# A change to a kernel

A Trainium2 kernel in raw Bass. Each change is traced through the code before it is run; then its result is given, and at the end why.

## The inputs

From the reference program:

~~~python
D_MODEL = 1024
BATCH = 1
SEQ = 256
DEPTH = 1
HEAD_DIM = 64
H_SB = 6
H_MOBA = 5
H_DSA = 5
W_SB = H_SB * HEAD_DIM
W_MOBA = H_MOBA * HEAD_DIM
W_DSA = H_DSA * HEAD_DIM
MOBA_BLOCK = 256
MOBA_TOPK = 3
MOBA_Q_CHUNK = 64
DSA_TOPK_MAX = 256
IDX_HEADS = 8
IDX_DIM = 64
Q_BLOCK = 128
D_FF = -(-8 * D_MODEL // (3 * 256)) * 256
N_BRANCH = 3
D_IN = 3 * W_SB + 3 * W_MOBA + 3 * W_DSA + IDX_HEADS * IDX_DIM + IDX_DIM + IDX_HEADS + N_BRANCH * D_MODEL
RMS_EPS = 1e-6
NEG_BIG = -1e30
ALIBI_HEADS = H_MOBA + H_DSA
kernel_name = "hybrid_sb_moba_dsa_adaln_sandwich"
_drawn_inputs = setup_inputs
def setup_inputs(seed: int = 0) -> dict:
    key = jax.random.key(seed)
    ks = jax.random.split(key, 16)
    nrm = lambda k, shape, s: jax.random.normal(k, shape, jnp.float32) * s
    L, D = DEPTH, D_MODEL
    return {
        "x": nrm(ks[0], (BATCH, SEQ, D), 1.0),
        "c": nrm(ks[1], (BATCH, D), 1.0),
        "w_ada": nrm(ks[2], (L, D, 6 * D), 0.5 * D ** -0.5),
        "b_ada": nrm(ks[3], (L, 6 * D), 0.01),
        "g_pre_mix": 1.0 + nrm(ks[4], (L, D), 0.02),
        "g_post_mix": 1.0 + nrm(ks[5], (L, D), 0.02),
        "w_in": nrm(ks[6], (L, D, D_IN), D ** -0.5),
        "b_gate": nrm(ks[7], (L, N_BRANCH * D), 0.01),
        "w_proj_sb": nrm(ks[8], (L, W_SB, D), W_SB ** -0.5),
        "w_proj_moba": nrm(ks[9], (L, W_MOBA, D), W_MOBA ** -0.5),
        "w_proj_dsa": nrm(ks[10], (L, W_DSA, D), W_DSA ** -0.5),
        "w_o": nrm(ks[11], (L, D, D), D ** -0.5),
        "g_pre_ffn": 1.0 + nrm(ks[12], (L, D), 0.02),
        "g_post_ffn": 1.0 + nrm(ks[13], (L, D), 0.02),
        "w_up": nrm(ks[14], (L, D, 2 * D_FF), D ** -0.5),
        "w_down": nrm(ks[15], (L, D_FF, D), D_FF ** -0.5),
    }
def setup_inputs(seed=0):
    import zlib
    import numpy as np
    out = dict(_drawn_inputs(seed))
    spreads = {}
    factors = {'b_ada': 2.875,
     'g_pre_mix': 2.873,
     'g_post_mix': 8.0,
     'b_gate': 21.505,
     'g_pre_ffn': 22.579,
     'g_post_ffn': 33.176}
    for name, (base, spread) in spreads.items():
        noise = np.random.default_rng([zlib.crc32(name.encode()), seed]).standard_normal(out[name].shape)
        drawn = base * np.exp(spread * noise) if base else spread * noise
        out[name] = __import__('jax').numpy.asarray(drawn.astype(out[name].dtype))
    for name, factor in factors.items():
        out[name] = (out[name] * factor).astype(out[name].dtype)
    return out
~~~

## The kernel

This version passes the check below. Parts that the changes do not touch are left out, as marked.

~~~python
from contextlib import ExitStack
import concourse.bass as bass
from concourse import mybir
F32 = mybir.dt.float32
F32R = mybir.dt.float32r
ALU = mybir.AluOpType
ACT = mybir.ActivationFunctionType
AX_X = mybir.AxisListType.X
P = 128
D = 1024
KC = D // P
S = 256
TT = S // P
HD = 64
H_SB, H_MB, H_DS, H_IX = 6, 5, 5, 8
# ... lines 16 to 19 left out
SCALE = HD ** -0.5
MASKED = -1e30
TAKEN = -3e38
SLOPES = [2.0 ** (-8.0 * (i + 1) / (H_MB + H_DS)) for i in range(H_MB + H_DS)]
CAUSAL = 3 * P
BANK = 512
# ... lines 26 to 28 left out
T_QIX, T_KIX, T_QMB, T_KMB, T_QSB, T_KSB, T_QDS, T_KDS, T_END = 0, 4, 5, 8, 11, 14, 17, 20, 23
V_MB, V_SB, V_DS = 0, W_MB, W_MB + W_SB
GATE_BLOCKS = 3 * D // BANK
MIX_BLOCKS = [(O_KIX, HD + H_IX), (O_QIX, W_IX), (O_QMB, W_MB), (O_KMB, W_MB), (O_VMB, W_MB),
# ... lines 33 to 35 left out
PROJ_COLS = 256
N_PROJ = D // PROJ_COLS
B_PROJ = N_MIX
B_WO = B_PROJ + N_PROJ
B_FFN = B_WO + 2
# ... lines 41 to 44 left out
    def features(b, tile, cols, base=0):
# ... lines 46 to 64 left out
UNITS = mix_units()
N_UNITS = len(UNITS)
# ... lines 67 to 92 left out
SOFT_NO = {n: i for i, n in enumerate(n for n in range(N_HEADS) if HEADS[n][0] != "sb")}
SB_NO = {n: i for i, n in enumerate(n for n in range(N_HEADS) if HEADS[n][0] == "sb")}
# ... lines 95 to 97 left out
    return sum(1 for m in SB_NO if m < n)
def pieces_at():
    plan = {}
    for b in range(N_MIX):
        us = [n for n, u in enumerate(UNITS) if u[0] == b]
        for q in range(4):
# ... lines 104 to 113 stand in the diff
EARLY_GATES = SIGMOID_FROM - FIRST_GATE
# ... lines 115 to 124 stand in the diff
LOADS = {b: 1 for b in range(B_FFN)}
LOADS.update({b: 5 for b in range(B_PROJ, B_WO)})
def raw_arrivals():
    count, out = [0, 0], []
    for r, (kind, b, _) in enumerate(RAW):
        count[r % 2] += 16 * (1 if kind == "ada" else LOADS[b])
        out.append(count[r % 2])
# ... lines 132 to 138 stand in the diff
    with ctx:
        def sb(name, shape, dt=F32, scope=ctx):
            return scope.enter_context(nc.sbuf_tensor(name, shape, dt))
        def sem(name):
            return ctx.enter_context(nc.semaphore(name))
        raw = [sb(f"raw{i}", [P, KC * BANK]) for i in range(2)]
        whi = [sb(f"whi{i}", [P, KC * BANK], F32R) for i in range(2)]
        wlo = [sb(f"wlo{i}", [P, KC * BANK], F32R) for i in range(2)]
        xt = sb("xt", [P, TT, D])
        hhi = sb("hhi", [P, KC, S], F32R)
# ... lines 149 to 154 stand in the diff
        crep = sb("crep", [P, KC, 32])
        ccol = sb("ccol", [P, KC])
        csil = sb("csil", [P, KC])
        col = [sb(f"col{g}", [P, 16]) for g in range(3)]
        ssq = sb("ssq", [P, 8, 2])
        var, root_, rinv = (sb(name, [P, 8]) for name in ("var", "root", "rinv"))
        warm = sb("warm", [P, 1])
        mrow = sb("mrow", [P, 2, BANK])
        select = sb("select", [P, 4, P])
        mix = ExitStack()
        v = sb("v", [P, TT, D], scope=mix)
        qk = sb("qk", [P, 3 * KC, S], scope=mix)
# ... lines 167 to 190 left out
        ada_end = [sb(f"ada_end{i}", [P, KC * BANK], scope=start) for i in range(2)]
# ... lines 192 to 197 left out
        fsil = [sb(f"fsil{i}", [P, 2, S], scope=ffn) for i in range(2)]
        fhi = [sb(f"fhi{i}", [P, 2, S], F32R, scope=ffn) for i in range(2)]
        flo = [sb(f"flo{i}", [P, 2, S], F32R, scope=ffn) for i in range(2)]
        ffn.close()
        psum = ctx.enter_context(nc.psum_tensor("psum", [P, 8, BANK], F32))
        bank = [psum[:, i, :] for i in range(8)]
# ... lines 204 to 211 stand in the diff
        x_in, c_in, rows_in, stored = sem("x_in"), sem("c_in"), sem("rows_in"), sem("stored")
        rows_set, consts = sem("rows_set"), sem("consts")
        w_hi, w_lo = sem("w_hi"), sem("w_lo")
        units = sem("units")
        unit_read = sem("unit_read")
        gemv = sem("gemv")
        c_ready = sem("c_ready")
        act_step, dve_step = sem("act_step"), sem("dve_step")
        ss_ready, var_ready, sqrt_ready, xn_ready = sem("ss_ready"), sem("var_ready"), sem("sqrt_ready"), sem("xn_ready")
        x_turned, h_act, h_dve, h_hi, h_lo = sem("x_turned"), sem("h_act"), sem("h_dve"), sem("h_hi"), sem("h_lo")
        wix_turned, wix_ready, dve_scaled = sem("wix_turned"), sem("wix_ready"), sem("dve_scaled")
        m_ready, m_turned, col_ready, m_spread, gb_ready = (sem("m_ready"), sem("m_turned"), sem("col_ready"),
                                                           sem("m_spread"), sem("gb_ready"))
        bg_in, bg_turned, bg_ready = sem("bg_in"), sem("bg_turned"), sem("bg_ready")
        logits, relu_ready, score_added, score_masked, sel_ready = (sem("logits"), sem("relu_ready"),
                                                                   sem("score_added"), sem("score_masked"), sem("sel_ready"))
        z_ready, y_ready, max_ready, exp_ready, p_ready = sem("z_ready"), sem("y_ready"), sem("max_ready"), sem("exp_ready"), sem("p_ready")
        p_turned, pt_ready = sem("p_turned"), sem("pt_ready")
        ln_ready, sp_ready, sp_masked, sums, a_ready, a_masked = (sem("ln_ready"), sem("sp_ready"), sem("sp_masked"),
                                                                 sem("sums"), sem("a_ready"), sem("a_masked"))
        o_ready, o_hi, o_lo = sem("o_ready"), sem("o_hi"), sem("o_lo")
        sig_ready, gated, merged, m_hi, m_lo = sem("sig_ready"), sem("gated"), sem("merged"), sem("m_hi"), sem("m_lo")
        x_new = sem("x_new")
        up_done, down_done, silu_done, f_ready, f_hi, f_lo = (sem("up_done"), sem("down_done"), sem("silu_done"),
                                                             sem("f_ready"), sem("f_hi"), sem("f_lo"))
        d_hi, d_lo, up_hi, up_lo = sem("d_hi"), sem("d_lo"), sem("up_hi"), sem("up_lo")
        block = ctx.enter_context(nc.Block())
        x_dram = x.rearrange("b (t p) d -> p (b t) d", p=P)
        out_dram = out.rearrange("b (t p) d -> p (b t) d", p=P)
        ada_dram = w_ada.rearrange("l (p k) n -> p (l k) n", k=KC)
        in_dram = w_in.rearrange("l (k p) n -> p (l k) n", p=P)
# ... lines 243 to 248 stand in the diff
                return buf[:, 0:KC * n].rearrange("p (k n) -> p k n", n=n)
            if b < B_WO:
                return buf[:, 0:N_OCH * PROJ_COLS].rearrange("p (k n) -> p k n", n=PROJ_COLS)
            if b < B_FFN:
                return buf[:, :].rearrange("p (k n) -> p k n", n=D)
            return buf[:, :].rearrange("p (k n) -> p k n", n=BANK)
        def block_parts(b):
            if b < N_MIX or b >= B_FFN:
# ... lines 257 to 262 left out
        @block.sync
        def _(sp):
            sp.dma_start(ccol[:, :], c.rearrange("b (p k) -> p (b k)", k=KC)).then_inc(c_in, 16)
            for t in range(TT):
                sp.dma_start(xt[:, t, :], x_dram[:, t, :]).then_inc(x_in, 16)
            def load(r):
                kind, b, u = RAW[r]
                dst, arrived = raw[r % 2], raw_in[r % 2]
# ... lines 271 to 277 stand in the diff
                if kind == "ada":
                    sp.dma_start(dst[:, :].rearrange("p (k n) -> p k n", k=2),
                                 ada_dram[:, 2 * u:2 * u + 2, 4 * BANK * b:4 * BANK * (b + 1)]).then_inc(arrived, 16)
                elif b < N_MIX:
                    c0, n = MIX_BLOCKS[b]
                    sp.dma_start(block_view(dst, b), in_dram[:, :, c0:c0 + n]).then_inc(arrived, 16)
                elif b < B_WO:
                    c0 = PROJ_COLS * (b - B_PROJ)
                    view = block_view(dst, b)
                    cols = slice(c0, c0 + PROJ_COLS)
                    for w, k0, n, last in ((w_proj_sb, 0, 3, None), (w_proj_moba, 3, 2, 7), (w_proj_dsa, 5, 2, 8)):
                        sp.dma_start(view[:, k0:k0 + n, :],
                                     w[0, 0:n * P, cols].rearrange("(k p) n -> p k n", p=P)).then_inc(arrived, 16)
                        if last is not None:
                            sp.dma_start(view[0:HD, last, :], w[0, n * P:n * P + HD, cols]).then_inc(arrived, 16)
                else:
                    k0 = 4 * (b - B_WO)
                    sp.dma_start(block_view(dst, b), wo_dram[:, k0:k0 + 4, :]).then_inc(arrived, 16)
            def load_rows(g):
                if g == 0:
                    sp.wait_ge(rows_set, 2)
                else:
                    sp.wait_ge(m_ready, g)
                sp.dma_start(brow[0:P:32, :], b_ada[0, 4 * BANK * g:4 * BANK * (g + 1)].rearrange("(j n) -> j n", n=BANK)).then_inc(rows_in, 16)
                for w, j in GAIN_ROWS[g]:
                    sp.dma_start(grow[32 * j:32 * j + 33:32, :], w.rearrange("l (j n) -> (l j) n", j=2)).then_inc(rows_in, 16)
            GAIN_ROWS = [[(g_pre_mix, 2)], [(g_post_mix, 0)], [(g_pre_ffn, 0), (g_post_ffn, 2)]]
            sp.dma_start(bgr[:, :], b_gate.rearrange("l (k p) -> (l k) p", p=P)).then_inc(bg_in, 16)
# ... lines 306 to 318 stand in the diff
                    sp.wait_ge(w_hi, 4 * (B_WO + 1 + i))
                    sp.wait_ge(w_lo, 4 * (B_WO + 1 + i))
                else:
                    sp.wait_ge(up_hi, 4 * (i - 1))
                    sp.wait_ge(up_lo, 4 * (i - 1))
                for a in range(2):
                    sp.dma_start(view[:, :, a, :], up_dram[:, :, bass.ds(i * FSTEP + FF * a, FSTEP)]).then_inc(raw_in[slot], 16)
                if first:
                    sp.wait_ge(units, BLOCK_DONE[B_WO - 1])
                    sp.wait_ge(merged, KC)
                else:
                    sp.wait_ge(d_hi, i - 1)
                    sp.wait_ge(d_lo, i - 1)
                sp.dma_start(draw[slot][:, :, :], down_dram[:, bass.ds(2 * i, 2), :]).then_inc(down_in[slot], 16)
# ... lines 333 to 345 left out
        def _(pool):
# ... lines 347 to 354 left out
            pool.affine_select(out=ident[:, :], in_=ident[:, :], compare_op=ALU.not_equal, fill=1.0,
                               base=0, pattern=[[-1, P]], channel_multiplier=1).then_inc(consts, 1)
            pool.affine_select(out=tri[:, :], in_=tri[:, :], compare_op=ALU.is_ge, fill=0.0,
                               base=0, pattern=[[-1, P]], channel_multiplier=1).then_inc(consts, 1)
            pool.tensor_copy(dist[:, :], bufa[0][:, :].bitcast(mybir.dt.int32)).then_inc(consts, 1)
            pool.wait_ge(consts, 8)
            for c0 in (0, 2 * P):
                pool.affine_select(out=dist[:, c0:c0 + P], in_=dist[:, c0:c0 + P], compare_op=ALU.is_ge, fill=MASKED,
                                   base=0, pattern=[[-1, P]], channel_multiplier=1).then_inc(consts, 1)
            for u in range(N_UNITS):
                if u == LOGITS_LAST:
                    pool.wait_ge(score_added, TT * H_IX)
                    for c0 in (0, 2 * P):
                        pool.affine_select(out=score[:, c0:c0 + P], in_=score[:, c0:c0 + P], compare_op=ALU.is_ge, fill=MASKED,
                                           base=0, pattern=[[-1, P]], channel_multiplier=1).then_inc(score_masked, 1)
                if u in SECOND_AT and SECOND_AT[u] in SB_NO:
# ... lines 371 to 373 left out
                    for c0 in (0, 2 * P):
                        pool.affine_select(out=buft[n % 2][:, c0:c0 + P], in_=buft[n % 2][:, c0:c0 + P], compare_op=ALU.is_gt, fill=0.0,
                                           base=0, pattern=[[1, P]], channel_multiplier=-1).then_inc(a_masked, 1)
                if u in EXP_AT and EXP_AT[u] in SB_NO:
# ... lines 378 to 380 left out
                    for c0 in (0, 2 * P):
                        pool.affine_select(out=bufp[n % 2][:, c0:c0 + P], in_=bufp[n % 2][:, c0:c0 + P], compare_op=ALU.is_gt, fill=0.0,
                                           base=0, pattern=[[1, P]], channel_multiplier=-1).then_inc(sp_masked, 1)
# ... lines 384 to 391 left out
        def _(act):
# ... lines 393 to 397 left out
            def cut_hi(b, q):
                if q == 0:
                    r = RAW_OF_BLOCK[b]
                    act.wait_ge(raw_in[r % 2], RAW_ARRIVED[r])
# ... lines 402 to 405 left out
                act.activation(block_view(whi[b % 2], b)[0:p, k0:k1, :], block_view(raw[r % 2], b)[0:p, k0:k1, :],
                               ACT.Copy).then_inc(w_hi, 1)
            def square_sum(j, n, src, squares):
                act.activation(squares, src, ACT.Square, accum_out=ssq[:, j, n:n + 1]).then_inc(ss_ready, 1)
            def root(j):
                act.wait_ge(var_ready, j + 1)
# ... lines 412 to 427 stand in the diff
                    act.activation(hhi[:, 4 * half:4 * half + 4, tokens], hx[:, t, 4 * half:4 * half + 4, :],
                                   ACT.Copy).then_inc(h_hi, 1)
            def take_unit(u):
                b, what, c0, n, dest = UNITS[u]
                src = bank[B_UNIT + u % 2]
                act.wait_ge(units, u + 1)
                if what == "index keys and weights":
                    act.activation(qk[0:HD, dest, :], src[0:HD, 0:S], ACT.Copy)
                    act.activation(qk[HD:2 * HD, dest, :], src[0:HD, 0:S], ACT.Copy)
                    ins = act.activation(wixt[HD:n, :], src[HD:n, 0:S], ACT.Copy)
                elif what == "features":
                    scale = SCALE if T_QSB <= dest < T_KSB else 1.0
                    ins = act.activation(qk[0:n, dest, :], src[0:n, 0:S], ACT.Copy, scale=scale)
                elif what == "values":
                    ins = act.activation(v[:, dest[0], dest[1]:dest[1] + n], src[:, 0:n], ACT.Copy)
                else:
                    if u == FIRST_GATE:
                        act.wait_ge(bg_ready, 1)
                    ins = act.activation(gates[:, dest, :], src[:, 0:S], ACT.Sigmoid if u >= SIGMOID_FROM else ACT.Identity,
                                         bias=bgc[:, dest:dest + 1])
                ins.then_inc(unit_read, 1)
# ... lines 449 to 451 left out
            load_roots()
            act.wait_ge(x_in, 16 * TT)
            for t in range(TT):
                for n in range(2):
                    cols = slice(BANK * n, BANK * (n + 1))
# ... lines 457 to 471 stand in the diff
                    if h >= 2:
                        act.wait_ge(score_added, TT * (h - 1))
                    act.activation(bufp[h % 2][:, :], bank[B_Z + h % 3][:, 0:CAUSAL], ACT.Relu).then_inc(relu_ready, 1)
                if u in EXP_AT and EXP_AT[u] in SOFT_NO:
                    n = EXP_AT[u]
# ... lines 477 to 483 left out
                    for t, (c0, c1) in enumerate(((0, P), (P, CAUSAL))):
                        ins = act.activation(bufp[n % 2][:, c0:c1], bufa[n % 2][:, c0:c1], ACT.Exp,
                                             scale=SLOPES[2 * h + (branch == "ds")],
                                             bias=smax[:, n % 2, t:t + 1], accum_out=ssum[:, n % 2, t:t + 1])
# ... lines 488 to 551 left out
            def norm_y(k, t):
                j = 2 + 2 * t if k == 0 else 6 + t
                for n in range(2):
# ... lines 555 to 558 left out
                    square_sum(j, n, bank[B_Y[k][t] + n][:, :], squares[n])
                root(j)
            def norm_new_x(t):
                for n in range(2):
                    act.wait_ge(x_new, 2 * t + n + 1)
                    square_sum(3 + 2 * t, n, xt[:, t, BANK * n:BANK * (n + 1)], squares[n])
                root(3 + 2 * t)
            squares = [f[:, :, :].rearrange("p j n -> p (j n)") for f in fsil]
            for q in range(4):
                cut_up_hi(0, 1, q, True)
# ... lines 569 to 577 stand in the diff
                act.activation(fsil[slot][:, j, :], bank[2 * (1 - slot) + j][:, 0:S], ACT.Silu).then_inc(silu_done, 1)
            def f_part(i, slot, j):
                act.wait_ge(f_ready, 2 * i + j + 1)
                act.activation(fhi[slot][:, j, :], fsil[slot][:, j, :], ACT.Copy).then_inc(f_hi, 1)
            def step(i, slot, first, last):
                if not last:
# ... lines 584 to 604 left out
        def _(dve):
# ... lines 606 to 610 left out
            def cut_lo(b, q):
# ... lines 612 to 614 left out
                dve.tensor_tensor(block_view(wlo[b % 2], b)[0:p, k0:k1, :], block_view(raw[r % 2], b)[0:p, k0:k1, :],
                                  block_view(whi[b % 2], b)[0:p, k0:k1, :].bitcast(F32), ALU.subtract).then_inc(w_lo, 1)
            def inverse_root(j, meanwhile=lambda: None):
                v, r, t = var[:, j:j + 1], rinv[:, j:j + 1], root_[:, j:j + 1]
                dve.wait_ge(ss_ready, 2 * j + 1)
                then(dve.tensor_scalar(v, ssq[:, j, 0:1], 1.0 / D, EPS, ALU.mult, ALU.add))
                dve.wait_ge(ss_ready, 2 * j + 2)
                dve.scalar_tensor_tensor(v, ssq[:, j, 1:2], 1.0 / D, v, ALU.mult, ALU.add).then_inc(var_ready, 1)
                meanwhile()
                dve.wait_ge(sqrt_ready, j + 1)
                then(dve.reciprocal(r, t))
                then(dve.tensor_scalar(t, v, r, r, ALU.mult, ALU.mult))
                then(dve.tensor_scalar(t, t, -0.5, 1.5, ALU.mult, ALU.add))
# ... lines 628 to 649 stand in the diff
                lo, hi = mrow[0:HD, g % 2, :], mrow[HD:P, g % 2, :]
                if g == 0:
                    ins = dve.scalar_tensor_tensor(hi, hi, 1.0, grow[HD:P, :], ALU.add, ALU.mult)
                elif g == 1:
                    ins = dve.tensor_tensor(lo, lo, grow[0:HD, :], ALU.mult)
                else:
                    dve.scalar_tensor_tensor(lo, lo, 1.0, grow[0:HD, :], ALU.add, ALU.mult)
                    ins = dve.tensor_tensor(hi, hi, grow[HD:P, :], ALU.mult)
                then(ins)
                dve.sem_inc(m_ready, 1)
            def columns(g):
                dve.wait_ge(m_turned, g + 1)
                then(dve.tensor_copy(col[g][:, :].rearrange("p (j c) -> p j c", j=4),
                                     bank[B_ROWS[g]][:, :].rearrange("p (c j r) -> p j c r", c=4, j=4)[:, :, :, 0]))
                dve.sem_inc(col_ready, 1)
            then(dve.memset(select[:, :, :], 0.0))
            for j in range(4):
                ins = dve.memset(select[32 * j:32 * j + 1, j, :], 1.0)
            then(ins)
            dve.wait_ge(c_ready, 1)
            dve.tensor_copy(crep[:, :, :], csil[:, :, None].to_broadcast([P, KC, 32])).then_inc(c_ready, 1)
            for t in range(TT):
                inverse_root(t)
            dve.wait_ge(consts, 7)
            for t in range(TT):
# ... lines 675 to 686 stand in the diff
                for b, q in PIECES_AT.get(u, []):
                    cut_lo(b, q)
                if u == 3:
                    dve.wait_ge(wix_turned, 1)
                    then(dve.tensor_copy(wix[:, :, :], bank[B_ADA][:, 0:TT * H_IX].rearrange("p (t h) -> p t h", t=TT)))
                    dve.sem_inc(wix_ready, 1)
                if u in LOGITS_AT:
                    h = LOGITS_AT[u]
                    dve.wait_ge(relu_ready, h + 1)
                    if h:
                        dve.wait_ge(score_added, TT * h)
                    for t, (c0, c1) in enumerate(((0, P), (P, CAUSAL))):
                        w = wix[:, t, h:h + 1]
                        if h == 0:
                            ins = dve.tensor_scalar(score[:, c0:c1], bufp[0][:, c0:c1], w, 0.0, ALU.mult, ALU.add)
                        else:
                            ins = dve.scalar_tensor_tensor(score[:, c0:c1], bufp[h % 2][:, c0:c1], w, score[:, c0:c1],
# ... lines 704 to 711 left out
                if u in NORM_AT and NORM_AT[u] in SOFT_NO:
# ... lines 713 to 716 left out
                    for t, (c0, c1) in enumerate(((0, P), (P, CAUSAL))):
                        ins = dve.tensor_scalar(bufp[n % 2][:, c0:c1], bufp[n % 2][:, c0:c1], ssum[:, n % 2, t:t + 1], None, ALU.mult)
# ... lines 719 to 730 left out
                if u in SCORES_AT and SCORES_AT[u] in SOFT_NO:
# ... lines 732 to 740 left out
                    for t, (c0, c1) in enumerate(((0, P), (P, CAUSAL))):
                        ins = dve.reduce_max(smax[:, n % 2, t:t + 1], bufa[n % 2][:, c0:c1], AX_X)
                    then(ins)
                    dve.tensor_scalar(smax[:, n % 2, :], smax[:, n % 2, :], -slope, None, ALU.mult).then_inc(max_ready, 1)
                if u in ROUND_AT:
# ... lines 746 to 750 left out
                    for t, c0, c1 in halves:
                        ins = dve.max(top8[:, t, :], src[:, c0:c1])
                    then(ins)
                    for t, c0, c1 in halves:
                        ins = dve.match_replace(work[:, c0:c1], top8[:, t, :], src[:, c0:c1], TAKEN)
# ... lines 756 to 787 left out
            def add_residual(k, t):
                j = 2 + 2 * t if k == 0 else 6 + t
                halves = [slice(BANK * n, BANK * (n + 1)) for n in range(2)]
                def gain(n):
                    dve.wait_ge(ss_ready, 2 * j + n + 1)
                    ins = dve.tensor_tensor(xn[:, t, halves[n]], bank[B_Y[k][t] + n][:, :], gb[k + 1][:, halves[n]], ALU.mult)
# ... lines 794 to 798 left out
                for n in range(2):
                    dve.wait_ge(dve_scaled, 2 * (2 * k + t) + n + 1)
                    dve.scalar_tensor_tensor(xt[:, t, halves[n]], xn[:, t, halves[n]], rinv[:, j:j + 1], xt[:, t, halves[n]],
                                             ALU.mult, ALU.add).then_inc(x_new, 1)
            def cut_up_lo(i, slot, q):
                dve.wait_ge(up_hi, 4 * i + q + 1)
                dve.tensor_tensor(block_view(wlo[slot], B_FFN)[:, 2 * q:2 * q + 2, :], block_view(raw[slot], B_FFN)[:, 2 * q:2 * q + 2, :],
                                  block_view(whi[slot], B_FFN)[:, 2 * q:2 * q + 2, :].bitcast(F32), ALU.subtract).then_inc(up_lo, 1)
            def cut_down_lo(i, slot):
                dve.wait_ge(d_hi, i + 1)
                dve.tensor_tensor(dlo[slot][:, :, :], draw[slot][:, :, :], dhi[slot][:, :, :].bitcast(F32), ALU.subtract).then_inc(d_lo, 1)
            for q in range(4):
                cut_up_lo(0, 1, q)
# ... lines 812 to 821 stand in the diff
                dve.tensor_tensor(fsil[slot][:, j, :], bank[2 * (1 - slot) + j][:, S:2 * S], fsil[slot][:, j, :], ALU.mult).then_inc(f_ready, 1)
            def f_rest(i, slot, j):
                dve.wait_ge(f_hi, 2 * i + j + 1)
                dve.tensor_tensor(flo[slot][:, j, :], fsil[slot][:, j, :], fhi[slot][:, j, :].bitcast(F32), ALU.subtract).then_inc(f_lo, 1)
            def step(i, slot, last):
# ... lines 827 to 844 left out
            for t in range(TT):
                add_residual(1, t)
        @block.tensor
        def _(pe):
            def three(dst, a, b, first, last):
# ... lines 850 to 874 stand in the diff
                    mm = pe.transpose(bank[B_ROWS[g]][:, P * n:P * (n + 1)], mrow[:, g % 2, P * n:P * (n + 1)], ident[:, :])
                mm.then_inc(m_turned, 1)
            def spread_rows(g):
                if g == 1:
                    pe.wait_ge(o_lo, N_HEADS)
                else:
                    pe.wait_ge(gb_ready, 2)
                for n in range(2):
                    j = n if g == 1 else 2 + n
                    pe.matmul(bank[6 + n][:, :], select[:, j, :], mrow[:, g % 2, :], start=True, stop=True).then_inc(m_spread, 1)
# ... lines 885 to 893 stand in the diff
                if u >= 2:
                    pe.wait_ge(unit_read, u - 1)
                w = [block_view(x[b % 2], b)[:, :, c0:c0 + n] for x in (whi, wlo)]
                for k in range(KC):
# ... lines 898 to 906 stand in the diff
                    else:
                        t = dest[0]
                        mm = three(bank[B_UNIT + u % 2][:, 0:n], [x[:, k, P * t:P * (t + 1)] for x in (hhi, hlo)],
                                   [x[:, k, :] for x in w], k == 0, k == KC - 1)
                mm.then_inc(units, 1)
            def query_major(dst, q, k, p0):
                pe.matmul(dst[:, 0:P], q[p0:p0 + HD, 0:P], k[p0:p0 + HD, 0:P], start=True, stop=True)
                return pe.matmul(dst[:, P:CAUSAL], q[p0:p0 + HD, P:S], k[p0:p0 + HD, :], start=True, stop=True)
            def key_major(dst, q, k, p0):
                pe.matmul(dst[:, 0:S], k[p0:p0 + HD, 0:P], q[p0:p0 + HD, :], start=True, stop=False, skip_group_check=True)
                return pe.matmul(dst[:, S:CAUSAL], k[p0:p0 + HD, P:S], q[p0:p0 + HD, P:S], start=False, stop=True,
# ... lines 918 to 928 left out
            def second(n):
# ... lines 930 to 935 left out
                else:
# ... lines 937 to 940 left out
                    for c in range(3):
                        mm = pe.transpose(bank[B_T][:, P * c:P * (c + 1)], bufp[n % 2][:, P * TURNED[c]:P * (TURNED[c] + 1)], ident[:, :])
                    mm.then_inc(p_turned, 1)
            def output(n):
# ... lines 945 to 952 left out
                dst, cols = bank[B_O + n % 2][p0:p0 + HD, :], slice(v0 + HD * h, v0 + HD * (h + 1))
                pe.matmul(dst[:, 0:S], v[:, 0, cols], a[:, 0:S], start=True, stop=False, skip_group_check=True)
                pe.matmul(dst[:, P:S], v[:, 1, cols], a[:, S:CAUSAL], start=False, stop=True, skip_group_check=True).then_inc(o_ready, 1)
            pe.wait_ge(consts, 7)
            for t in range(TT):
                turn_x(0, t)
# ... lines 959 to 966 stand in the diff
                if u == 2:
                    pe.wait_ge(unit_read, 1)
                    pe.wait_ge(m_ready, 1)
                    for t in range(TT):
                        mm = pe.transpose(bank[B_ADA][:, H_IX * t:H_IX * (t + 1)], wixt[HD:HD + H_IX, P * t:P * (t + 1)],
# ... lines 972 to 978 stand in the diff
                    h = LOGITS_AT[u]
                    if h == 0:
                        pe.wait_ge(unit_read, 5)
                        pe.wait_ge(bg_ready, 1)
                    if h >= 3:
                        pe.wait_ge(relu_ready, h - 2)
                    query_major(bank[B_Z + h % 3], qk[:, T_QIX + h // 2, :], qk[:, T_KIX, :], HD * (h % 2)).then_inc(logits, 1)
# ... lines 986 to 991 left out
            for f in range(KC):
                b = B_PROJ + f // 2
                if f % 2 == 0:
                    pe.wait_ge(w_hi, 4 * (b + 1))
                    pe.wait_ge(w_lo, 4 * (b + 1))
                if f == 0:
                    pe.wait_ge(o_hi, N_HEADS)
                    pe.wait_ge(o_lo, N_HEADS)
                if f < 2:
                    pe.wait_ge(unit_read, N_UNITS)
                else:
                    pe.wait_ge(gated, 3 * (f - 1))
                w = [block_view(x[b % 2], b)[:, :, P * (f % 2):P * (f % 2 + 1)] for x in (whi, wlo)]
                for i, branch in enumerate(("sb", "mb", "ds")):
                    for c, ch in enumerate(BRANCH_CHUNKS[branch]):
                        rows_ = P if ch < FULL_OCH else HD
                        mm = three(bank[2 * i + f % 2][:, 0:S], [x[0:rows_, ch, :] for x in w],
                                   [ohi[0:rows_, ch, :], olo[0:rows_, ch, :]], c == 0, c == 2)
                mm.then_inc(units, 1)
                if f in SPREAD_AT:
                    spread_rows(SPREAD_AT[f])
            def out_part(t, half, n, kk):
                b, k = B_WO + half, 4 * half + kk
                return three(bank[B_Y[0][t] + n][:, :], [x[:, k, P * t:P * (t + 1)] for x in (hhi, hlo)],
                             [block_view(x[b % 2], b)[:, kk, BANK * n:BANK * (n + 1)] for x in (whi, wlo)],
                             k == 0, k == KC - 1)
            pe.wait_ge(gb_ready, 4)
            for t in range(TT):
                if t == 1:
                    pe.wait_ge(gated, 3 * KC)
                for kk in range(4):
# ... lines 1023 to 1026 left out
                    for n in range(2):
                        mm = out_part(t, 0, n, kk)
# ... lines 1029 to 1032 left out
            for t in range(TT):
                for n in range(2):
                    for kk in range(4):
                        mm = out_part(t, 1, n, kk)
# ... lines 1037 to 1039 left out
            def up_tile(i, slot, j, first):
                dst = bank[2 * (1 - slot) + j]
                for a in range(2):
                    for k in range(KC):
# ... lines 1044 to 1046 left out
                        mm = three(dst[:, S * a:S * (a + 1)], w, [hhi[:, k, :], hlo[:, k, :]], k == 0, k == KC - 1)
# ... lines 1048 to 1055 left out
            def down_part(i, slot, t, n, first, last):
                for j in range(2):
                    mm = three(bank[B_Y[1][t] + n][:, :], [x[:, j, P * t:P * (t + 1)] for x in (fhi[slot], flo[slot])],
# ... lines 1059 to 1088 left out
TURNED = (0, 1, 2)
# ... lines 1090 to 1092 left out
def kernel(**inputs):
# ... lines 1094 to 1099 left out
    for name in _INS:
        a = _np.ascontiguousarray(inputs[name])
        arrays[f"in_{name}_dram"] = a
        args.append(nc.dram_tensor(f"in_{name}_dram", a.shape, _mybir.dt.from_np(a.dtype), kind="ExternalInput").ap())
    for i, (shape, dtype) in enumerate(_OUTS):
        dt = _mybir.dt.from_np(_np.dtype(dtype))
        args.append(nc.dram_tensor(f"out_{i}_dram", shape, dt, kind="ExternalOutput").ap())
# ... lines 1107 to 1109 left out
~~~

## The check

Each version is built for the chip and then run in the instruction-level simulator with its race detector on. The run must end, and the outputs must be finite and agree with the reference within bounds. A version can fail by a data race, a semaphore race, a deadlock, NaN or inf, wrong values, a read of memory that it has not written, or a refusal by the build. The simulator fills memory that was never written with NaN and refuses most reads of bytes that still belong to an earlier tile.

## Change 1, to the kernel above

~~~diff
--- before.py
+++ after.py
@@ -104,10 +104,16 @@
             plan.setdefault(us[q * len(us) // 4], []).append((b + 1, q))
     return plan
 PIECES_AT = pieces_at()
-ADA_AFTER = dict(zip((2, 4, 6, 8, 10, 11, 13, 15), ((g, u) for g in (1, 2) for u in range(4))))
+ADA_PARTS = 2 * KC
+ADA_USE = [5 + 3 * n for n in range(KC)]
+ADA_USE += [31 + (N_UNITS - 4 - 31) * n // (KC - 1) for n in range(KC)]
+ADA_AT = {u: n for n, u in enumerate(ADA_USE)}
+ADA_LOAD_AT = {1: 0}
+ADA_LOAD_AT.update({u + 1: n + 1 for n, u in enumerate(ADA_USE[:-1])})
+GEMV_DONE = [4, 4 + KC, 4 + 2 * KC]
+ROWS_AT = {ADA_USE[g * KC - 1] + 1: g for g in (1, 2)}
 SPREAD_AT = {1: 1, 3: 2}
-ADA_AT = {min(n for n, x in enumerate(UNITS) if x[0] == b): gu for b, gu in ADA_AFTER.items()}
-ROWS_AT = {u + 1: g for u, (g, part) in ADA_AT.items() if part == 3}
+ROWS_LOAD_AFTER = {2: 1, 13: 2}
 TURN_AT = {u + 1: g for u, g in ROWS_AT.items()}
 COLUMNS_AT = {u + 1: g for u, g in TURN_AT.items()}
 SIGMOID_FROM = max(EXP_AT) + 4
@@ -115,10 +121,7 @@
 SIGMOID_BATCHES = 3
 def raw_uses():
     uses = [("ada", 0, u) for u in range(2)]
-    for b in range(B_FFN):
-        uses.append(("block", b, 0))
-        if b in ADA_AFTER:
-            uses.append(("ada", *ADA_AFTER[b]))
+    uses += [("block", b, 0) for b in range(B_FFN)]
     return uses
 RAW = raw_uses()
 N_RAW = len(RAW)
@@ -132,7 +135,6 @@
     return out, count
 RAW_ARRIVED, RAW_COUNT = raw_arrivals()
 RAW_OF_BLOCK = {b: r for r, (kind, b, _) in enumerate(RAW) if kind == "block"}
-RAW_OF_ADA = {(g, u): r for r, (kind, g, u) in enumerate(RAW) if kind == "ada"}
 def decoder_layer(nc, x, c, w_ada, b_ada, g_pre_mix, g_post_mix, w_in, b_gate, w_proj_sb,
                   w_proj_moba, w_proj_dsa, w_o, g_pre_ffn, g_post_ffn, w_up, w_down, out):
     ctx = ExitStack()
@@ -149,6 +151,7 @@
         hlo = sb("hlo", [P, KC, S], F32R)
         xn = sb("xn", [P, TT, D])
         hx = xn[:, :, :].rearrange("p t (k n) -> p t k n", n=P)
+        ada_part = xn[:, :, :].rearrange("p t n -> p (t n)")
         diag = [xn[:, t, D - P:D] for t in range(TT)]
         h32 = xn[:, :, :].rearrange("p t (k n) -> p (t k) n", n=S)
         ident = sb("ident", [P, P])
@@ -204,8 +207,9 @@
         B_UNIT, B_Z, B_T, B_ADA, B_O = 0, 2, 4, 5, 6
         B_ROWS = (7, B_ADA, B_ADA)
         B_Y = ((6, 0), (4, 6))
-        B_TURNED = ((0, 2), (2, 4))
+        B_TURNED = (2, 4)
         ada_in = [sem(f"ada_in{i}") for i in range(2)]
+        part_in = sem("part_in")
         raw_in = [sem(f"raw_in{i}") for i in range(2)]
         down_in = [sem(f"down_in{i}") for i in range(2)]
         pool_step = sem("pool_step")
@@ -243,6 +247,8 @@
         up_dram = w_up.rearrange("l (k p) n -> p (l k) n", p=P)
         down_dram = w_down.rearrange("l (k p) n -> p (l k) n", p=P)
         wo_dram = w_o.rearrange("l (k p) n -> p (l k) n", p=P)
+        def turned(c):
+            return bank[c // 2][:, S * (c % 2):S * (c % 2 + 1)]
         def block_view(buf, b):
             if b < N_MIX:
                 n = MIX_BLOCKS[b][1]
@@ -271,7 +277,7 @@
                 if r >= 2:
                     before, b0, u0 = RAW[r - 2]
                     if before == "ada":
-                        sp.wait_ge(gemv, 4 * b0 + u0 + 1)
+                        sp.wait_ge(gemv, u0 + 1)
                     else:
                         sp.wait_ge(w_hi, 4 * (b0 + 1))
                         sp.wait_ge(w_lo, 4 * (b0 + 1))
@@ -306,13 +312,14 @@
             load(0)
             load(1)
             for i in range(2):
-                sp.dma_start(ada_end[i][:, :].rearrange("p (k n) -> p k n", k=2),
-                             ada_dram[:, 4 + 2 * i:6 + 2 * i, 0:4 * BANK]).then_inc(ada_in[i], 16)
+                for kk in range(2):
+                    k = 4 + 2 * i + kk
+                    sp.dma_start(ada_end[i][:, 4 * BANK * kk:4 * BANK * (kk + 1)], ada_dram[:, k, 0:4 * BANK]).then_inc(ada_in[i], 16)
             load_rows(0)
             for r in range(2, N_RAW):
                 load(r)
-                if RAW[r][0] == "ada" and RAW[r][2] == 1:
-                    load_rows(RAW[r][1])
+                if RAW[r][1] in ROWS_LOAD_AFTER:
+                    load_rows(ROWS_LOAD_AFTER[RAW[r][1]])
             def load_step(i, slot, first):
                 view = block_view(raw[slot], B_FFN).rearrange("p k (a n) -> p k a n", a=2)
                 if first:
@@ -412,16 +419,14 @@
                 act.activation(root_[:, j:j + 1], var[:, j:j + 1], ACT.Sqrt).then_inc(sqrt_ready, 1)
             def load_roots():
                 act.activation(warm[:, :], crep[:, 0, 0:1], ACT.Sqrt, scale=0.0, bias=1.0)
-            def modulate(k, t):
-                shift, gain = (col[0][:, 0:8], col[0][:, 8:16]) if k == 0 else (col[1][:, 8:16], col[2][:, 0:8])
-                base = B_TURNED[k][t]
-                j = 2 * k + t
+            def modulate(t):
+                j = TT + t
                 act.wait_ge(x_turned, 2 * j + 1)
-                act.wait_ge(col_ready, 1 if k == 0 else 3)
+                act.wait_ge(col_ready, 3)
                 tokens = slice(P * t, P * (t + 1))
                 for c in range(4):
-                    ins = act.activation(hx[:, t, c, :], bank[base][:, P * c:P * (c + 1)], ACT.Identity,
-                                         bias=shift[:, c:c + 1], scale=gain[:, c:c + 1])
+                    ins = act.activation(hx[:, t, c, :], bank[B_TURNED[t]][:, P * c:P * (c + 1)], ACT.Identity,
+                                         bias=col[1][:, 8 + c:9 + c], scale=col[2][:, c:c + 1])
                 ins.then_inc(h_act, 1)
                 for half, ready in enumerate((h_act, h_dve)):
                     act.wait_ge(ready, j + 1)
@@ -457,15 +462,30 @@
                     square_sum(t, n, xt[:, t, cols], xn[:, t, cols])
             for t in range(TT):
                 root(t)
+            act.preload_act_table_set("natural_log_exp_and_others")
             for q in range(4):
                 cut_hi(0, q)
-            for t in range(TT):
-                modulate(0, t)
-            act.preload_act_table_set("natural_log_exp_and_others")
+            act.wait_ge(x_turned, 2 * TT)
+            act.wait_ge(col_ready, 1)
+            for pair in range(4):
+                if pair % 2 == 0:
+                    for c in (2 * pair, 2 * pair + 1):
+                        ins = act.activation(h32[:, c, :], turned(c), ACT.Identity, bias=col[0][:, c:c + 1],
+                                             scale=col[0][:, 8 + c:9 + c])
+                    ins.then_inc(h_act, 1)
+                act.wait_ge(h_dve if pair % 2 else h_act, pair // 2 + 1)
+                act.activation(hhi[:, 2 * pair:2 * pair + 2, :], h32[:, 2 * pair:2 * pair + 2, :], ACT.Copy).then_inc(h_hi, 1)
             for u in range(N_UNITS):
                 for b, q in PIECES_AT.get(u, []):
                     cut_hi(b, q)
                 take_unit(u)
+                if u in ADA_LOAD_AT:
+                    n = ADA_LOAD_AT[u]
+                    if n == 0:
+                        act.wait_ge(h_lo, 4)
+                    else:
+                        act.wait_ge(gemv, 4 + n)
+                    act.dma_start(ada_part, ada_dram[:, n % KC, 4 * BANK * (1 + n // KC):4 * BANK * (2 + n // KC)]).then_inc(part_in, 16)
                 if u in LOGITS_AT:
                     h = LOGITS_AT[u]
                     act.wait_ge(logits, h + 1)
@@ -569,9 +589,9 @@
             norm_y(0, 0)
             norm_new_x(0)
             norm_y(0, 1)
-            modulate(1, 0)
+            modulate(0)
             norm_new_x(1)
-            modulate(1, 1)
+            modulate(1)
             cut_down_hi(0, 1, True)
             def silu_tile(i, slot, j):
                 act.wait_ge(up_done, 2 * i + j + 1)
@@ -628,22 +648,20 @@
                 then(dve.tensor_scalar(r, r, t, None, ALU.mult))
             def spread_root(j, t):
                 dve.tensor_scalar(diag[t], ident[:, :], rinv[:, j:j + 1], None, ALU.mult).then_inc(xn_ready, 1)
-            def modulate(k, t):
-                shift, gain = (col[0][:, 0:8], col[0][:, 8:16]) if k == 0 else (col[1][:, 8:16], col[2][:, 0:8])
-                base = B_TURNED[k][t]
-                j = 2 * k + t
+            def modulate(t):
+                j = TT + t
                 dve.wait_ge(x_turned, 2 * j + 2)
                 tokens = slice(P * t, P * (t + 1))
                 for c in range(4, 8):
-                    ins = dve.tensor_scalar(hx[:, t, c, :], bank[base + 1][:, P * (c - 4):P * (c - 3)], gain[:, c:c + 1],
-                                            shift[:, c:c + 1], ALU.mult, ALU.add)
+                    ins = dve.tensor_scalar(hx[:, t, c, :], bank[B_TURNED[t] + 1][:, P * (c - 4):P * (c - 3)], col[2][:, c:c + 1],
+                                            col[1][:, 8 + c:9 + c], ALU.mult, ALU.add)
                 ins.then_inc(h_dve, 1)
                 for half in range(2):
                     dve.wait_ge(h_hi, 2 * j + half + 1)
                     dve.tensor_tensor(hlo[:, 4 * half:4 * half + 4, tokens], hx[:, t, 4 * half:4 * half + 4, :],
                                       hhi[:, 4 * half:4 * half + 4, tokens].bitcast(F32), ALU.subtract).then_inc(h_lo, 1)
             def rows(g):
-                dve.wait_ge(gemv, 4 * (g + 1))
+                dve.wait_ge(gemv, GEMV_DONE[g])
                 dve.wait_ge(rows_in, (32, 64, 112)[g])
                 m = mrow[:, g % 2, :]
                 then(dve.tensor_tensor(m, bank[B_ADA][:, :], brow[:, :], ALU.add))
@@ -675,12 +693,20 @@
                 spread_root(t, t)
             dve.wait_ge(bg_turned, 1)
             dve.tensor_copy(bgc[:, :], bank[4][:, 0:3 * KC]).then_inc(bg_ready, 1)
+            rows(0)
             for q in range(4):
                 cut_lo(0, q)
-            rows(0)
             columns(0)
-            for t in range(TT):
-                modulate(0, t)
+            dve.wait_ge(x_turned, 2 * TT)
+            for pair in range(4):
+                if pair % 2 == 0:
+                    for c in (2 * pair + 2, 2 * pair + 3):
+                        ins = dve.tensor_scalar(h32[:, c, :], turned(c), col[0][:, 8 + c:9 + c], col[0][:, c:c + 1],
+                                                ALU.mult, ALU.add)
+                    ins.then_inc(h_dve, 1)
+                dve.wait_ge(h_hi, pair + 1)
+                dve.tensor_tensor(hlo[:, 2 * pair:2 * pair + 2, :], h32[:, 2 * pair:2 * pair + 2, :],
+                                  hhi[:, 2 * pair:2 * pair + 2, :].bitcast(F32), ALU.subtract).then_inc(h_lo, 1)
             def reach(n):
                 return dsel if HEADS[n][0] == "ds" else dist
             for u in range(N_UNITS):
@@ -812,10 +838,10 @@
             for t in range(TT):
                 add_residual(0, t)
                 if t:
-                    modulate(1, t - 1)
+                    modulate(t - 1)
                 inverse_root(3 + 2 * t)
                 spread_root(3 + 2 * t, t)
-            modulate(1, TT - 1)
+            modulate(TT - 1)
             cut_down_lo(0, 1)
             def f_tile(i, slot, j):
                 dve.wait_ge(silu_done, 2 * i + j + 1)
@@ -850,25 +876,28 @@
                 pe.matmul(dst, a[0], b[0], start=first, stop=False)
                 pe.matmul(dst, a[0], b[1], start=False, stop=False)
                 return pe.matmul(dst, a[1], b[0], start=False, stop=last)
-            def products(g, u):
-                if u == 0 and g:
+            def product(k, w):
+                for j in range(4):
+                    mm = pe.matmul(bank[B_ADA][32 * j:32 * j + 32, :], crep[:, k, :], w[:, BANK * j:BANK * (j + 1)],
+                                   start=k == 0, stop=k == KC - 1, tile_position=(0, 32 * j))
+                return mm
+            def first_products():
+                for u in range(4):
+                    if u < 2:
+                        pe.wait_ge(raw_in[u], RAW_ARRIVED[u])
+                    for kk in range(2):
+                        if u >= 2:
+                            pe.wait_ge(ada_in[u - 2], 16 * (kk + 1))
+                        buf = raw[u] if u < 2 else ada_end[u - 2]
+                        mm = product(2 * u + kk, buf[:, 4 * BANK * kk:4 * BANK * (kk + 1)])
+                    mm.then_inc(gemv, 1)
+            def later_product(n):
+                if n == 0:
                     pe.wait_ge(wix_ready, 1)
-                    if g == 2:
-                        pe.wait_ge(col_ready, g)
-                if g == 0 and u >= 2:
-                    pe.wait_ge(ada_in[u - 2], 16)
-                    buf = ada_end[u - 2]
-                else:
-                    r = RAW_OF_ADA[(g, u)]
-                    pe.wait_ge(raw_in[r % 2], RAW_ARRIVED[r])
-                    buf = raw[r % 2]
-                w = buf[:, :].rearrange("p (k n) -> p k n", k=2)
-                for kk in range(2):
-                    k = 2 * u + kk
-                    for j in range(4):
-                        mm = pe.matmul(bank[B_ADA][32 * j:32 * j + 32, :], crep[:, k, :], w[:, kk, BANK * j:BANK * (j + 1)],
-                                       start=k == 0, stop=k == KC - 1, tile_position=(0, 32 * j))
-                mm.then_inc(gemv, 1)
+                elif n == KC:
+                    pe.wait_ge(col_ready, 2)
+                pe.wait_ge(part_in, 16 * (n + 1))
+                product(n % KC, ada_part).then_inc(gemv, 1)
             def turn_rows(g):
                 pe.wait_ge(m_ready, g + 1)
                 for n in range(4):
@@ -885,9 +914,12 @@
             def turn_x(k, t):
                 pe.wait_ge(xn_ready, 2 * k + t + 1)
                 for half in range(2):
-                    for c in range(4):
-                        c0 = P * (4 * half + c)
-                        mm = pe.matmul(bank[B_TURNED[k][t] + half][:, P * c:P * (c + 1)], xt[:, t, c0:c0 + P], diag[t], start=True, stop=True)
+                    for c in range(4 * half, 4 * half + 4):
+                        if k == 0:
+                            dst = turned(c)[:, P * t:P * (t + 1)]
+                        else:
+                            dst = bank[B_TURNED[t] + half][:, P * (c % 4):P * (c % 4 + 1)]
+                        mm = pe.matmul(dst, xt[:, t, P * c:P * (c + 1)], diag[t], start=True, stop=True)
                     mm.then_inc(x_turned, 1)
             def unit(u):
                 b, what, c0, n, dest = UNITS[u]
@@ -898,9 +930,9 @@
                     if k % 2 == 0 and (u == 0 or UNITS[u - 1][0] != b):
                         pe.wait_ge(w_hi, 4 * b + k // 2 + 1)
                         pe.wait_ge(w_lo, 4 * b + k // 2 + 1)
-                    if u == 0 and k % 4 == 0:
-                        pe.wait_ge(h_hi, 2 + k // 4 + 1)
-                        pe.wait_ge(h_lo, 2 + k // 4 + 1)
+                    if u == 0 and k % 2 == 0:
+                        pe.wait_ge(h_hi, k // 2 + 1)
+                        pe.wait_ge(h_lo, k // 2 + 1)
                     if what != "values":
                         mm = three(bank[B_UNIT + u % 2][0:n, 0:S], [x[:, k, :] for x in w], [hhi[:, k, :], hlo[:, k, :]],
                                    k == 0, k == KC - 1)
@@ -959,8 +991,7 @@
             pe.wait_ge(bg_in, 16)
             pe.transpose(bank[4][:, 0:3 * KC], bgr[:, :], ident[0:3 * KC, 0:3 * KC]).then_inc(bg_turned, 1)
             pe.wait_ge(c_ready, 2)
-            for u in range(4):
-                products(0, u)
+            first_products()
             turn_rows(0)
             for u in range(N_UNITS):
                 unit(u)
@@ -972,7 +1003,7 @@
                                           ident[HD:HD + H_IX, HD:HD + H_IX])
                     mm.then_inc(wix_turned, 1)
                 if u in ADA_AT:
-                    products(*ADA_AT[u])
+                    later_product(ADA_AT[u])
                 if u in TURN_AT:
                     turn_rows(TURN_AT[u])
                 if u in LOGITS_AT:
~~~

### Trace

1. Hunks in order.
 - Schedule: `ADA_PARTS`, `ADA_USE`, `ADA_AT`, `ADA_LOAD_AT`, `GEMV_DONE`, `ROWS_AT`, `ROWS_LOAD_AFTER`.
 - `raw_uses`: only two "ada" entries remain, followed by the blocks. `RAW_OF_ADA` goes.
 - `ada_part` is a flat view of `xn`, [P, 2048]. `B_TURNED` shrinks, `part_in` is a new semaphore, and `turned(c)` covers banks 0 to 3.
 - SP: the gemv wait becomes `u0 + 1`. Each `ada_end[i]` is loaded by two DMAs on `ada_in[i]`. `load_rows` follows blocks 2 and 13.
 - ACT: `modulate(t)` serves only the second norm. The first norm works in pairs on `h32`. ACT issues the `ada_part` DMAs.
 - DVE: the same split, `rows(0)` moves before `cut_lo`, and gemv thresholds change.
 - PE: `first_products`, `later_product`, a new `turn_x` destination, and `unit(0)` waits per pair.

2. Schedule. The feature tiles give 23 units, the values 6 and the gates 24, so `N_UNITS` is 53. `ADA_USE` is 5, 8, ..., 26, then 31, 33, 36, 38, 41, 43, 46, 49. All are distinct. Loads sit at 1, 6, 9, ..., 27, 32, ..., 47. `ROWS_AT` is {27: 1, 50: 2}, turns are at 28 and 51, columns at 29 and 52. All lie inside the loop.

3. Raw slots. Entries are ada 0, ada 1, then block b at r = b+2, so slot b%2 agrees with `whi[b % 2]`. `load(2)` overwrites `raw[0]` after gemv 1, and `load(3)` overwrites `raw[1]` after gemv 2. With 17 mix blocks, four projections and two `w_o` blocks, the last is block 22 in slot 0. Block 21 in slot 1 matches the first FFN load into slot 1 waiting `4 * (B_WO + 1 + i)`. Slot parity holds.

4. Does `ada_in` tell the two halves apart? SP runs, for each i, two copies `ada_end[i][:, 4 * BANK * kk:4 * BANK * (kk + 1)]`, each ending `.then_inc(ada_in[i], 16)`, with no wait between them. PE for u=2 runs `pe.wait_ge(ada_in[u - 2], 16 * (kk + 1))`. At kk=0 it asks for 16 and then reads columns 0 to 2047 of `ada_end[0]`; at kk=1 it asks for 32.
 Both DMAs can be in flight when PE waits for 16, and together they add 32. The Trainium skill's DMA page says 16 SDMA engines finish independently, each adding 1, and that two in-flight DMAs sharing a semaphore can fill each other's count. Eight increments from kk=0 and eight from kk=1 meet the 16 while half of kk=0's data has not landed.
 Does issue order on SP close it? The same page says completion is not FIFO per issuing engine. Does some earlier wait cover it? PE's preceding waits are on `raw_in[0]` and `raw_in[1]`, separate semaphores for earlier transfers; neither proves these landed. Before the change there was one DMA per `ada_in` semaphore and a wait of 16, the whole sum. The wait at kk=0 now can be met by different increments. The case repeats for u=3 with `ada_in[1]`.

5. Do other printed waits take a partial sum? `x_in` is awaited at `16 * TT`, the total. `rows_in` is awaited at 32, 64 and 112, totals after 2, 4 and 7 DMAs; `load_rows(g)` first waits `m_ready` g, so the next group cannot add early. Projection blocks wait `RAW_ARRIVED`, the sum after all five parts. `part_in` has one DMA outstanding: load n waits gemv 4+n, met only after product n-1, which itself waited 16n. The partial wait is confined to `ada_in`.

6. `ada_part` over `xn`. Load 0 waits `h_lo` 4, reached after DVE has read all of `h32` in its last subtraction; that in turn waited `h_hi` 4, so the ACT copies are finished too. `diag` lies in `xn` as well, and its PE reads ended before `x_turned` 4, on which both engines wait before writing `h32`. Product 15 comes at unit 49, ahead of the projections. Gate and merge lines that touch `h32` later are partly left out and are not judged.

7. First norm in PSUM. `turned(c)` puts c=0,1 in bank 0, 2,3 in bank 1, 4,5 in bank 2, 6,7 in bank 3. ACT reads banks 0 and 2, DVE banks 1 and 3: no shared bank. Unit 0 overwrites bank 0 after `h_hi` 1, which follows `h_act` 1 (chunks 0 and 1 read). Unit 1 overwrites bank 1 after unit 0 passed `h_hi` 2, which followed `h_dve` 1. Counts end at `h_act` 2, `h_dve` 2, `h_hi` 4, `h_lo` 4, `x_turned` 4; the second norm with j = 2, 3 waits `h_act` 3, `h_hi` 5 and `x_turned` 5 first. The bases agree.

8. Deadlock? DVE's `rows(0)` needs gemv 4 and `rows_in` 32, neither depending on `cut_lo`. ACT at unit 32 waits gemv 13, from product 8 at PE unit 31, which waits `col_ready` 2 from DVE unit 29, which needs PE's turn at unit 28. Each link points to an earlier unit. SP after block 13 waits `m_ready` 2 from DVE unit 27, with blocks 12 and 13 already requested; the cycle does not form.

9. Bank 5. Product 0 waits `wix_ready`, after DVE copied the turned weights. Product 8 waits `col_ready` 2, after `columns(1)` read bank 5. Group g=1 ends at gemv 12, g=2 at gemv 20, as `GEMV_DONE` gives. Each quadrant starts at k=0 and stops at k=7, and the four j write different quadrants.

10. Legality. An ACT-issued copy is HWDGE and has equal dtypes; its shape is [P, 2048] on both sides. `pe.matmul` operands keep the earlier dtypes and shapes. Nothing here is refused by a printed rule.

11. Weighing. Slots, banks, the `xn` reuse and the gemv order hold on the printed lines. The `ada_in` wait of 16 over two unordered DMAs does not; it is met very early, in the first modulation product. It is likely to be reported as a wait that different increments can satisfy, with the unordered read of `ada_end` as its consequence. The forecast is a semaphore race. The remaining doubt is whether the detector accepts the queue order of the two copies.

Verdict before the run: it fails with a semaphore race (chance of passing: 14 in 100).

### Result

The version failed with a semaphore race.

~~~text
SemaphoreRace: PE (I-1952) waits for semaphore $100 ada_in0 >= 16, which can be met by SP (I-58) (incremented it to 16) and also by SP (I-59) (incremented it to 32): on hardware the wait may pass after either.
~~~

## Trying a fix

Step 4 found this: the message's PE wait, `ada_in0` >= 16, is the kk = 0 wait at u = 2, and SP's I-58 and I-59 are the two copies into `ada_end[0]`. Each copy needs its own semaphore, which keeps the split; `ada_in[1]` needs the same.

~~~diff
--- before.py
+++ after.py
@@ -209,5 +209,5 @@
         B_Y = ((6, 0), (4, 6))
         B_TURNED = (2, 4)
-        ada_in = [sem(f"ada_in{i}") for i in range(2)]
+        ada_in = [sem(f"ada_in{i}") for i in range(4)]
         part_in = sem("part_in")
         raw_in = [sem(f"raw_in{i}") for i in range(2)]
@@ -315,5 +315,5 @@
                 for kk in range(2):
                     k = 4 + 2 * i + kk
-                    sp.dma_start(ada_end[i][:, 4 * BANK * kk:4 * BANK * (kk + 1)], ada_dram[:, k, 0:4 * BANK]).then_inc(ada_in[i], 16)
+                    sp.dma_start(ada_end[i][:, 4 * BANK * kk:4 * BANK * (kk + 1)], ada_dram[:, k, 0:4 * BANK]).then_inc(ada_in[k - 4], 16)
             load_rows(0)
             for r in range(2, N_RAW):
@@ -888,5 +888,5 @@
                     for kk in range(2):
                         if u >= 2:
-                            pe.wait_ge(ada_in[u - 2], 16 * (kk + 1))
+                            pe.wait_ge(ada_in[2 * u + kk - 4], 16)
                         buf = raw[u] if u < 2 else ada_end[u - 2]
                         mm = product(2 * u + kk, buf[:, 4 * BANK * kk:4 * BANK * (kk + 1)])
~~~

Chunks 4 to 7 map to `ada_in[0]` through `ada_in[3]` on both SP and PE, and each semaphore receives one increment of 16, so every wait takes the whole sum of its own copy. Two more semaphores should fit. The remaining risk is a second fault that the first message hid, most likely in the reuse of `xn` as `ada_part` beside left-out lines, or in the new order of rows and products. Chance of passing: 84 in 100.

The patched version failed with a data race.

~~~text
PsumBankConflict: PSUM bank conflict (core 0): PE WRITE(psum) and the earlier DVE READ(psum) both use PSUM bank 5, partitions 0-31, and nothing orders them: the earlier instruction is DVE instruction #255 and engine PE is only synchronized with DVE instructions through #254. Two engines may not access one 2048-byte PSUM bank within the same 32-partition quadrant at the same time, reads included and whether or not their bytes overlap (here partitions 0-127 on DVE and 0-127 on PE): the bank is one single-ported RAM per partition and the hardware does not arbitrate. On trn2 the NEFF runs to completion and NRT reports TRAINIUM_NC_ERROR_TYPE_PSUM_COLLISION (NRT_EXEC_COMPLETED_WITH_ERR, code 1004), a colliding read can return corrupted data and a colliding Activation or DVE write is mostly dropped; measured for every pairing of a PE write, an Activation read or write and a DVE read or write in one block, clean across quadrants and across banks. Order the two with a semaphore wait, or put them on different banks. (neuron-cc's scheduler fences such pairs, in a pass concourse does not run; Ti
~~~

### A second try, on top of the first

The `ada_in` fault is gone and a second one that it hid now shows. In the message, cut at its end, a PE write meets DVE's earlier read #255 in bank 5, partitions 0-127; PE is synchronized with DVE only through #254. The read is likely `columns(2)`, which the new `COLUMNS_AT` puts at unit 52, the last one. The projection at f = 1 writes `bank[2 * i + f % 2]`, which is bank 5 for i = 2. PE's `unit_read` wait concerns ACT, and the `w_lo` wait is likely met by the cut that precedes `columns(2)` in the same DVE iteration. The change set this off by moving the group's end so late. PE must wait for `col_ready` 3, needed first at f = 1, since f = 0 uses banks 0, 2 and 4.

~~~diff
--- before.py
+++ after.py
@@ -1031,4 +1031,6 @@
                 if f < 2:
                     pe.wait_ge(unit_read, N_UNITS)
+                    if f == 1:
+                        pe.wait_ge(col_ready, 3)
                 else:
                     pe.wait_ge(gated, 3 * (f - 1))
~~~

`col_ready` reaches 3 only after `then` around the copy in `columns(2)`, so the write to bank 5 follows the read. No cycle forms: `columns(2)` needs the PE turn at unit 51, before the projections. Later PE writes to bank 5 follow this wait in PE order. The remaining doubt is left-out code after the units, where another order may have rested on the earlier, now moved, groups. Chance of passing: 82 in 100.

The patched version passed the check.

The pass confirms that both faults are gone in the simulator; the patched version was not run on a chip. It cures both and keeps the split copies. The second patched version differs from the first in that wait alone, so the pass shows that the read of bank 5 comes before `col_ready` reaches 3. The call of `columns` is left out, so that the read is the one in `columns(2)` is inferred from the printed lines. The wait also holds the bank 1 and 3 products of f = 1 until then.

## Why change 1 failed

The deciding rule is in the message and in the Trainium skill's DMA page: a count that two transfers in flight share can be filled by increments from both. A chip run (not run) could therefore read stale weights; this is harm, not only a checker objection. Before the change, one DMA carried each semaphore, and the wait took its whole sum.

The second run adds the rule of the PSUM page: two engines may not access one bank in one 32-partition quadrant at the same time, whatever the bytes. The chip does not arbitrate, so the reader's completion must be waited for. Before the change, the column copy came at unit 48, ahead of the last `cut_lo` pieces, and PE's wait for those pieces likely ordered it too.

The trace in hindsight. Step 4 decided the first fault, and its cause is right. Step 11 is false twice. "in the first modulation product": the wait stands before k=4, the fifth of eight. "Slots, banks, the `xn` reuse and the gemv order hold on the printed lines": the second run reported a race on bank 5. Step 9 followed that bank only through the modulation products and stopped before the projections, which write it again. The unit count of 53, and with it the unit 48 above, rests partly on left-out lines. The first result settles the detector doubt.

To carry over. When one DMA is split in two, check that no wait uses a partial sum of a semaphore both copies increment while both are in flight. When an access to PSUM moves to another place in the order, recheck which wait orders it against the other engines' accesses to that bank in the same quadrant.
